# A change to a kernel

A Trainium2 kernel in raw Bass. Each change is traced through the code before it is run; then its result is given, and at the end why.

## The inputs

From the reference program:

~~~python
D_MODEL = 1024
BATCH = 1
SEQ = 512
DEPTH = 1
SSM_HEADS = 16
SSM_HEAD_DIM = 64
SSM_WIDTH = SSM_HEADS * SSM_HEAD_DIM
SSM_GROUPS = 2
SSM_STATE = 128
CONV_WIDTH = 4
CHUNK = 128
CONV_DIM = SSM_WIDTH + 2 * SSM_GROUPS * SSM_STATE
ATT_HEADS = 16
ATT_HEAD_DIM = 64
ATT_WIDTH = ATT_HEADS * ATT_HEAD_DIM
Q_BLOCK = 128
MIX_WIDTH = SSM_WIDTH + ATT_WIDTH
D_FF = 4 * D_MODEL
SPLITS = [SSM_WIDTH,
          SSM_WIDTH + CONV_DIM,
          SSM_WIDTH + CONV_DIM + SSM_HEADS,
          SSM_WIDTH + CONV_DIM + SSM_HEADS + ATT_WIDTH,
          SSM_WIDTH + CONV_DIM + SSM_HEADS + 2 * ATT_WIDTH,
          SSM_WIDTH + CONV_DIM + SSM_HEADS + 3 * ATT_WIDTH]
IN_COLS = SPLITS[-1] + ATT_HEADS
DEEPNORM_ALPHA = (2.0 * DEPTH) ** 0.25
DEEPNORM_BETA = (8.0 * DEPTH) ** -0.25
LN_EPS = 1e-5
RMS_EPS = 1e-5
HEAD_DIM = 64
N_Q_HEADS = 8
N_KV_HEADS = 2
Q_REP = N_Q_HEADS // N_KV_HEADS
ATTN_WIDTH = N_Q_HEADS * HEAD_DIM
KV_WIDTH = N_KV_HEADS * HEAD_DIM
WINDOW = 128
def setup_inputs(seed=0):
    out = dict(first_inputs(seed))
    for name, value in second_inputs(seed + 1).items():
        if name != "x":
            out[name + "_2"] = value
    return out
def setup_inputs(seed=0):
    import zlib
    import numpy as np
    out = dict(_drawn_inputs(seed))
    spreads = {}
    factors = {'conv_b': 6.241,
     'ln1_b': 2.981,
     'ln2_b': 3.117,
     'b_in_2': 3.012,
     'sinks_2': 50.595,
     'ln_v_g_2': 5.92,
     'ln_v_b_2': 25.869,
     'b_spatial_2': 4.199,
     'b_router_2': 3.664,
     'b_gate_2': 8.0,
     'b_up_2': 8.0,
     'b_down_2': 6.376,
     'ln2_b_2': 2.851,
     'b_out_2': 2.905}
    for name, (base, spread) in spreads.items():
        noise = np.random.default_rng([zlib.crc32(name.encode()), seed]).standard_normal(out[name].shape)
        drawn = base * np.exp(spread * noise) if base else spread * noise
        out[name] = __import__('jax').numpy.asarray(drawn.astype(out[name].dtype))
    for name, factor in factors.items():
        out[name] = (out[name] * factor).astype(out[name].dtype)
    return out
~~~

## The kernel

This version passes the check below. Parts that the changes do not touch are left out, as marked.

~~~python
from contextlib import ExitStack
import concourse.bass as bass
from concourse import mybir
F32 = mybir.dt.float32
BF16 = mybir.dt.bfloat16
I32 = mybir.dt.int32
U32 = mybir.dt.uint32
ALU = mybir.AluOpType
ACT = mybir.ActivationFunctionType
AX_X = mybir.AxisListType.X
P = 128
D = 1024
S = 512
T = S // P
KB = D // P
HALF = 512
# ... lines 17 to 27 left out
ALPHA = 2.0 ** 0.25
EPS = 1e-5
NEG = -1e30
EXPERTS = 32
# ... lines 32 to 35 left out
TOP_K = 4
CAP = 64
MAX_SLOTS = S * TOP_K // CAP + EXPERTS - 1
LIST = MAX_SLOTS + 1
# ... lines 40 to 46 left out
def plan_weights(A):
# ... lines 48 to 52 left out
    gates = 0
# ... lines 54 to 77 left out
class Weights:
    def __init__(self, nc, ctx, A):
# ... lines 80 to 82 left out
        self.landed = [ctx.enter_context(nc.semaphore(f"weights_landed{i}")) for i in range(RING)]
# ... lines 84 to 123 left out
    def step(ins):
        count[0] += 1
        ins.then_inc(sem, 1)
        eng.wait_ge(sem, count[0])
    return step
def bc_mid(ap, n):
    return ap.unsqueeze(1).to_broadcast([ap.shape[0], n, ap.shape[-1]])
def bc_last(ap, n):
    return ap.unsqueeze(2).to_broadcast([ap.shape[0], ap.shape[-1], n])
# ... lines 133 to 135 left out
def stage_prepare(nc, A, G):
    with ExitStack() as ctx:
        def sb(name, shape, dt=F32):
            return ctx.enter_context(nc.sbuf_tensor(name, shape, dt))
        sem = G.sem
# ... lines 141 to 152 left out
        ps = G.ps
# ... lines 154 to 283 left out
def stage_streams(nc, A, G):
    with ExitStack() as ctx:
        def sb(name, shape, dt=F32):
            return ctx.enter_context(nc.sbuf_tensor(name, shape, dt))
        sem = G.sem
        ps = G.ps
# ... lines 290 to 301 left out
        gates = sb("gate_rows", [P, 2, HALF])
# ... lines 303 to 523 left out
def stage_mixer(nc, A, G):
# ... lines 525 to 528 left out
    with ExitStack() as ctx:
        def sb(name, shape, dt=F32):
            return ctx.enter_context(nc.sbuf_tensor(name, shape, dt))
        sem = G.sem
        ps = G.ps
        B_PROJ, B_LOG, B_TR, B_X, B_Y, B_PV = 0, 2, 4, 5, 6, 7
# ... lines 535 to 881 left out
        def sem(x):
            return G.sem(f"{name}_{x}")
        self.nc, self.G, self.gain, self.shift = nc, G, gain, shift
        self.u_ok, self.var_ok, self.root_ok = sem("u_ok"), sem("var_ok"), sem("root_ok")
        self.normed, self.step, self.gain_in = sem("normed"), sem("step"), sem("gain_in")
# ... lines 887 to 895 left out
        nc, X = self.nc, self.G.X
# ... lines 897 to 907 left out
        nc, X = self.nc, self.G.X
# ... lines 909 to 913 left out
        nc, X = self.nc, self.G.X
# ... lines 915 to 920 left out
def stage_out(nc, A, G):
    with ExitStack() as ctx:
        def sb(name, shape, dt=F32):
            return ctx.enter_context(nc.sbuf_tensor(name, shape, dt))
        sem = G.sem
        ps = G.ps
# ... lines 927 to 929 left out
        sq_ok, added, ss_done, ss_read, rt_ok, r_ok, scaled = (sem(x) for x in (
# ... lines 931 to 967 left out
        def _(pe):
# ... lines 969 to 985 left out
            def turn_x(t):
                pe.wait_ge(ln.ready, t + 1)
                for k in range(KB):
                    m = nc.tensor.transpose(ps[:, TURN[t][k // 4], (k % 4) * P:(k % 4 + 1) * P], G.X[:, t, k * P:(k + 1) * P],
                                            G.ident[:])
                m.then_inc(turned, 1)
# ... lines 992 to 1060 left out
class SevenProducts:
# ... lines 1062 to 1069 left out
    def product(self, f, name, j):
        return 14 * f + 2 * self.ORDER.index(name) + j + 1
# ... lines 1072 to 1094 left out
def stage_ffn(nc, A, G):
    with ExitStack() as ctx:
        def sb(name, shape, dt=F32):
            return ctx.enter_context(nc.sbuf_tensor(name, shape, dt))
        sem = G.sem
        ps = G.ps
# ... lines 1101 to 1170 left out
        def _(pe):
# ... lines 1172 to 1221 left out
            def turn_x(t):
                pe.wait_ge(ln.ready, t + 1)
                if t >= 2:
                    pe.wait_ge(h_ok, 2 * (t - 1))
                for k in range(KB):
                    m = nc.tensor.transpose(ps[:, 2 * (t % 2) + k // 4, (k % 4) * P:(k % 4 + 1) * P],
                                            G.X[:, t, k * P:(k + 1) * P], G.ident[:])
                m.then_inc(turned, 1)
# ... lines 1230 to 1253 left out
        def _(dve):
# ... lines 1255 to 1298 left out
            def down(g):
                f = 2 * g + 1
                y = lambda name: y_operand(f, name)
                def keep(*names):
                    for name in names if g else ():
                        for j in range(2):
                            rows = kept(name)[:, j, :]
                            dve.wait_ge(seven.done, seven.product(f, name, j))
                            seven.wait_kept(dve, g - 1, name, j)
                            nc.vector.tensor_tensor(rows, rows, bank(f, name, j), ALU.add).then_inc(seven.kept_dve, 1)
                for h in range(2):
                    G.W.wait(dve, ("down", g, h))
                seven.t_first(dve, f, y)
                keep("P1", "P2")
                seven.t_second(dve, f, y)
                keep("P3", "P7", "P6", "P5", "P4")
# ... lines 1315 to 1362 left out
def stage_second(nc, A, G):
    NB = 2 * T
    with ExitStack() as ctx:
        def sb(name, shape, dt=F32):
            return ctx.enter_context(nc.sbuf_tensor(name, shape, dt))
        sem = G.sem
        ps = G.ps
# ... lines 1370 to 1417 left out
        def _(pool):
# ... lines 1419 to 1427 left out
            for n in range(NB):
# ... lines 1429 to 1433 left out
                if n == NB - 2:
                    pool.wait_ge(q["gn_mid"], 1)
                    for i, op in ((0, ALU.mult), (1, ALU.add)):
                        nc.gpsimd.tensor_tensor(g[:], g[:], bc_mid(lnr[:, i, :], T), op).then_inc(q["gn_ok"], 1)
                        pool.wait_ge(q["gn_ok"], i + 1)
        @block.scalar
        def _(act):
# ... lines 1441 to 1444 left out
            for n in range(NB):
# ... lines 1446 to 1452 left out
                x.then_inc(q["exp_ok"], 1)
# ... lines 1454 to 1469 left out
            for b in range(2):
                act.wait_ge(q["sgT_done"], 2 * b + 2)
                nc.scalar.copy(mixT[:, 4 + 2 * b + 1, :], ps[:, 4 + 2 * b + 1, :]).then_inc(q["sgT_ok"], 1)
# ... lines 1473 to 1486 left out
        def _(pe):
# ... lines 1488 to 1523 left out
            def logits(n):
                blk, kv = n // 2, n % 2
                if n:
                    pe.wait_ge(q["exp_ok"], n)
# ... lines 1528 to 1549 left out
            def values(n):
# ... lines 1551 to 1554 left out
                for h in range(4):
                    out = ps[HEAD * (h % 2):HEAD * (h % 2) + HEAD, 6, (h // 2) * P:(h // 2 + 1) * P]
                    first = 0 if blk else 1
# ... lines 1558 to 1561 left out
            def spatial_turned():
# ... lines 1563 to 1565 left out
                nc.tensor.transpose(ps[:, 7, 0:8], bsp_rows[:], G.ident[0:8, 0:8]).then_inc(q["wt_done"], 1)
# ... lines 1567 to 1569 left out
            def spatial_gate():
# ... lines 1571 to 1573 left out
                pe.wait_ge(q["exp_ok"], NB)
# ... lines 1575 to 1609 left out
            def turn_x(t):
                pe.wait_ge(ln.ready, t + 1)
                if t:
                    pe.wait_ge(q["h_ok"], 2 * t)
                for k in range(KB):
                    m = nc.tensor.transpose(ps[:, 4 + k // 4, (k % 4) * P:(k % 4 + 1) * P], G.X[:, t, k * P:(k + 1) * P],
                                            G.ident[:])
                m.then_inc(q["turned"], 1)
# ... lines 1618 to 1639 left out
        def _(dve):
# ... lines 1641 to 1679 left out
            def inverse(n):
                dve.wait_ge(q["esink_ok"], n + 1)
                dve.wait_ge(q["exp_ok"], n + 1)
                sm(nc.vector.tensor_tensor(st[:, 4, :], st[:, 2, :], st[:, 3, :], ALU.add))
                nc.vector.reciprocal(st[:, 5, :], st[:, 4, :]).then_inc(q["rinv_ok"], 1)
# ... lines 1685 to 1687 left out
            def spatial_weights():
                dve.wait_ge(q["wt_done"], 1)
                for h in range(2):
                    nc.vector.tensor_tensor(wspT[:, 4 * h:4 * h + 4, :], ps[:, 4 + h, :].rearrange("p (g n) -> p g n", n=P),
                                            bc_mid(G.tri[:], 4), ALU.mult).then_inc(q["wt_ok"], 1)
                nc.vector.tensor_copy(bsp[:], ps[:, 7, 0:8]).then_inc(q["wt_ok"], 1)
            def gate_mean():
                dve.wait_ge(q["gelu_ok"], T)
                nc.vector.tensor_reduce(gs[:, 0, :], g3, AX_X, ALU.add).then_inc(q["gn_mid2"], 1)
# ... lines 1697 to 1704 left out
            def gate_scaled():
                dve.wait_ge(q["groot_ok"], 1)
                step(nc.vector.reciprocal(gs[:, 3, :], gs[:, 2, :]))
                nc.vector.tensor_tensor(g3, g3, bc_last(gs[:, 3, :], HEAD), ALU.mult).then_inc(q["gn_mid"], 1)
            sm = chain(dve, q["sm_step"])
            for n in range(NB):
# ... lines 1711 to 1721 left out
                first = 0 if n // 2 else 1
# ... lines 1723 to 1745 left out
            def finish(t):
# ... lines 1747 to 1754 left out
                nc.vector.tensor_scalar(mv[:, t, 2:3], mv[:, t, 1:2], EPS, None, ALU.add).then_inc(ln.var_ok, 1)
                nc.vector.scalar_tensor_tensor(out=x, in0=x, scalar=mv[:, t, 0:1], in1=ln.gb[:, 0, :], op0=ALU.subtract,
                                               op1=ALU.mult).then_inc(ln.normed, 1)
                dve.wait_ge(ln.root_ok, t + 1)
# ... lines 1759 to 1773 left out
            dve.wait_ge(ln.gain_in, 32)
# ... lines 1775 to 1786 left out
def stage_route(nc, A, G):
    TK = T * TOP_K
    E = EXPERTS
    ctx = G.stage
    def sb(name, shape, dt=F32):
        return ctx.enter_context(nc.sbuf_tensor(name, shape, dt))
    sem = G.sem
    ps = G.ps
    X = G.experts
    top, idx, neg = G.top, G.top_at, G.neg_top
    iota, rank, steps, tok, tok2, upper, place = G.iota, G.rank, G.steps, G.tok, G.tok2, G.upper, G.place
    idxf = sb("choice_expert", [P, T, TOP_K])
    ex = sb("gate_exp", [P, T, TOP_K])
    gsum = sb("gate_sum", [P, 2, T])
    oh = sb("choice_onehot", [P, TK, E])
    pick = sb("picked", [P, TK, E])
    mem = sb("members", [P, T, E])
# ... lines 1804 to 1811 left out
    colhot = sb("col_onehot", [P, TK, P])
    slothot = sb("slot_token_gate", [P, TK, 2, LIST])
    G.late_tiles = [colhot[:, 4 * n:4 * n + 4, :].rearrange("p a s -> p (a s)") for n in range(4)]
# ... lines 1815 to 1823 left out
    before = sb("slots_before", [E, E])
    Z = sb("slot_places", [E, LIST])
    upto = sb("upto_row", [P, 2, E])
    sef = sb("slot_expertf", [P, LIST])
    new = sb("slot_new", [P, LIST])
# ... lines 1829 to 1841 stand in the diff
        sp.dma_start(X.b_down[:], A["b_down_2"][0]).then_inc(X.down_rows_in, 16)
        X.prefetch(sp)
# ... lines 1844 to 1852 stand in the diff
    def _(act):
        for m, name in enumerate(("b_gate_2", "b_up_2")):
            act.dma_start(X.b_rows[:, m, :], A[name][0]).then_inc(X.rows_in[m], 16)
# ... lines 1856 to 1879 stand in the diff
        pe.wait_ge(tab_ok, 1)
# ... lines 1881 to 1900 stand in the diff
        nc.vector.memset(new[:, 0:1], 0.0)
        step(nc.vector.tensor_copy(idxf[:], idx[:, :, 0:TOP_K]))
        step(nc.vector.tensor_tensor(oh[:], bc_mid(iota[:, 0:E], TK), bc_last(idxf[:].rearrange("p t k -> p (t k)"), E),
# ... lines 1904 to 1918 stand in the diff
                                       op1=ALU.subtract)
        step(nc.vector.tensor_tensor(sq[:], nrow[0:E, :], eye, ALU.mult))
        nc.vector.tensor_scalar(key[:, 0:FIXED], numbers[:, 0:FIXED], -1.0, None, ALU.mult)
        step(nc.vector.tensor_reduce(n_col[:], sq[:], AX_X, ALU.add))
        step(nc.vector.tensor_tensor(sq[:], key[:], eye, ALU.mult))
        step(nc.vector.tensor_reduce(k_col[:], sq[:], AX_X, ALU.add))
        step(nc.vector.tensor_scalar(sq[:], key[:], k_col[:, 0:1], None, ALU.is_gt))
        step(nc.vector.tensor_reduce(r_col[:], sq[:], AX_X, ALU.add))
        step(nc.vector.tensor_scalar(M[:], place[:], r_col[:, 0:1], None, ALU.is_equal))
        step(nc.vector.tensor_tensor(sq[:], M[:], numbers, ALU.mult))
        step(nc.vector.tensor_reduce(p_col[:], sq[:], AX_X, ALU.add))
# ... lines 1930 to 1936 stand in the diff
            x = nc.vector.tensor_tensor(pick4[:, t], oh4[:, t], bc_mid(ps[:, 1, t * E:(t + 1) * E], TOP_K), ALU.mult)
        dve.wait_ge(hop, 1)
        nc.vector.tensor_scalar(before[:], ps[0:E, 6, 0:E], p_col[:, 0:1], n_col[:, 0:1], ALU.is_gt, ALU.mult)\
            .then_inc(before_ok, 1)
        step(x)
        step(nc.vector.tensor_reduce(sel[:], pick[:], AX_X, ALU.add))
        dve.wait_ge(hop, 2)
# ... lines 1944 to 1953 stand in the diff
        choice_gates = G.gates[:].rearrange("p t k -> p (t k)")
        for h in range(2):
            at = slice(8 * h, 8 * h + 8)
            nc.vector.tensor_tensor(colhot[:, at, :], bc_mid(rank[:], 8), bc_last(col[:, at], P), ALU.is_equal)
            step(nc.vector.tensor_tensor(slothot[:, at, 0, :], bc_mid(iota[:, 0:LIST], 8), bc_last(sl[:, at], LIST),
                                         ALU.is_equal))
            step(nc.vector.tensor_tensor(slothot[:, at, 1, :], slothot[:, at, 0, :], bc_last(choice_gates[:, at], LIST),
# ... lines 1961 to 1974 left out
        dve.wait_ge(hop, 4)
        step(nc.vector.tensor_scalar(sef[:], ps[:, 7, 4 * E:4 * E + LIST], float(E - 1), None, ALU.min))
        nc.vector.tensor_scalar(G.slot_bias[:], sef[:], 2.0 * KB, None, ALU.mult)
        nc.vector.tensor_scalar(G.slot_need[:], sef[:], 16.0, 16.0, ALU.mult, ALU.add)
# ... lines 1979 to 1987 stand in the diff
class Experts:
    MATS = 3
    PARTS = 4
    B_BIAS = 2
    def __init__(self, nc, ctx, A, G):
        self.nc, self.A = nc, A
        self.ring = ctx.enter_context(nc.sbuf_tensor("expert_ring", [P, self.MATS + 1, KB, D], F32))
        self.bias_T = ctx.enter_context(nc.sbuf_tensor("expert_bias_T", [P, EXPERTS * 2 * KB], F32))
# ... lines 1996 to 1999 left out
        self.xg = ctx.enter_context(nc.sbuf_tensor("slot_x", [P, HALF], F32))
        self.ids = ctx.enter_context(nc.sbuf_tensor("slot_ids", [P, 1], I32))
        self.down_rows_in = ctx.enter_context(nc.semaphore("down_bias_rows_in"))
        self.share_T = ctx.enter_context(nc.sbuf_tensor("gate_matrix_T", [EXPERTS, S], F32))
        self.landed = [[ctx.enter_context(nc.semaphore(f"expert_landed{m}_{c}")) for c in range(self.PARTS)]
                       for m in range(self.MATS)]
    def load(self, sp, m, c, e, place=None):
        w = self.A[("w_gate_2", "w_up_2", "w_down_2")[m]][0]
        k0, nk = c * KB // self.PARTS, KB // self.PARTS
        src = w[bass.ds(e, 1), k0 * P:(k0 + nk) * P, :].rearrange("a (p k) n -> p (a k) n", p=P)
        sp.dma_start(self.ring[:, m if place is None else place, k0:k0 + nk, :], src).then_inc(self.landed[m][c], 16)
    def bias_product(self, ps, t, b):
        for h in range(2):
            x = self.nc.tensor.matmul(ps[:, b + h, :], self.share_T[:, t * P:(t + 1) * P],
                                      self.b_down[:, h * HALF:(h + 1) * HALF], start=True, stop=True)
        return x
    def turn_bias(self, pe, ps, m):
        pe.wait_ge(self.rows_in[m], 16)
        for k in range(KB):
            rows = paired_rows(self.b_rows[:, m, (k % 2) * HALF:(k % 2 + 1) * HALF], k // 2)
            x = self.nc.tensor.matmul(ps[:, self.B_BIAS, (m * KB + k) * EXPERTS:(m * KB + k + 1) * EXPERTS],
                                      rows, self.place_onehot[:], start=True, stop=True)
        return x
# ... lines 2023 to 2026 left out
def stage_experts(nc, A, G):
    X = G.experts
    PARTS = X.PARTS
    ctx = G.stage
    def sb(name, shape, dt=F32):
        return ctx.enter_context(nc.sbuf_tensor(name, shape, dt))
    sem = G.sem
    ps = G.ps
    xg, ids = X.xg, X.ids
    xTg = sb("slot_xT_gate", [P, 4, P])
    gate_tok, up_tok, y = G.late_tiles[0:3]
    gt, up, sg = (x.rearrange("p (k c) -> p k c", c=CAP) for x in G.late_tiles[3:6])
    hT, xTu = (x.rearrange("p (j n) -> p j n", n=P) for x in G.late_tiles[6:8])
# ... lines 2040 to 2046 stand in the diff
    final_hot = [G.hT[:, m, :] for m in range(2)]
    y_last = gate_tok
    away, final_at = sb("tile_starts", [P, T]), sb("final_token_at", [P, 2, T])
# ... lines 2050 to 2056 stand in the diff
    stats = sb("ln2b_stats", [P, T, 2, 6])
    mv = sb("ln2b_mv", [P, T, 4])
    gain_shift = G.hT[:, 4:8, :].rearrange("p (a k) s -> p a (k s)", a=2)
    moved = [sem(f"ex_gate_moved{c}") for c in range(PARTS)]
    used = [[sem(f"ex_{x}_used{c}") for c in range(PARTS)] for x in ("gate", "up", "down")]
    q["g_done"], q["u_done"], q["d_done"] = (x[PARTS - 1] for x in used)
    B_G, B_U, B_D, B_X, B_GT, B_UT = 0, 1, 2, 3, 4, 5
    lower, higher = slice(0, CAP), slice(CAP, P)
    block = G.block
    def loop(eng, body, ending=None):
# ... lines 2067 to 2073 left out
    def need(eng, i):
        src = G.slot_need[0:1, i:i + 1] if isinstance(i, int) else G.slot_need[0:1, bass.ds(i, 1)]
        return eng.value_load(src, min_val=16, max_val=16 * EXPERTS)
    @block.sync
    def _(sp):
# ... lines 2079 to 2081 left out
        sp.wait_ge(G.list_ok, 1)
# ... lines 2083 to 2097 left out
        for a, name in enumerate(("ln2_g_2", "ln2_b_2")):
            sp.dma_start(gain_shift[:, a, :], A[name][0:1, :].to_broadcast([P, D])).then_inc(q["gain_in"], 16)
        for t in range(T):
            sp.wait_ge(q["scaled"], t + 1)
            sp.dma_start(A["out"][0, t * P:(t + 1) * P, :], G.X[:, t, :]).then_inc(q["out_done"], 16)
        sp.wait_ge(q["out_done"], 16 * T)
    @block.gpsimd
    def _(pool):
# ... lines 2106 to 2109 left out
        def gather(i):
            at = slice(i, i + 1) if isinstance(i, int) else bass.ds(i, 1)
            nc.gpsimd.tensor_copy(ids[:], G.slot_tokens[:, at]).then_inc(q["ids_ok"], 1)
            pool.wait_ge(q["ids_ok"], i + 1)
            hold(i)
            nc.gpsimd.indirect_dma_start(xg[:], None, G.h_dram[:, :], bass.IndirectOffsetOnAxis(ids[:, 0:1], 0))\
                .then_inc(G.xg_in, 16)
        def body(i, first):
            pool.wait_ge(q["x_turned"], i + 1)
            gather(i + 1)
        nc.gpsimd.memset(tick[:, 0:2], 0.0).then_inc(q["tick_ok"], 1)
        pool.wait_ge(q["tick_ok"], 1)
# ... lines 2122 to 2127 stand in the diff
        pool.wait_ge(G.xg_in, last * 16 + 32)
        for c in range(PARTS):
            pool.wait_ge(moved[c], last)
        pool.wait_ge(G.y_out, before * 32)
        nc.gpsimd.tensor_tensor(tick[:, 2:3], tick[:, 0:1], tick[:, 0:1], ALU.add).then_inc(q["stored"], 1)
        pool.wait_ge(q["stored"], 1)
        for n in range(T * TOP_K):
            if n == KB:
                pool.wait_ge(q["g_done"], last + 1)
                nc.gpsimd.tensor_tensor(tick[:, 2:3], tick[:, 0:1], tick[:, 0:1], ALU.add).then_inc(q["stored"], 1)
                pool.wait_ge(q["stored"], 2)
# ... lines 2139 to 2141 left out
    def _(act):
# ... lines 2143 to 2148 left out
        def x_for_gate(i):
            act.wait_ge(q["x_turned"], i + 1)
            nc.scalar.copy(flat(xTg), ps[:, B_X, :]).then_inc(q["xg_ok"], 1)
        def x_for_up(i):
            nc.scalar.copy(flat(xTu), ps[:, B_X, :]).then_inc(q["xu_ok"], 1)
        def gate_copy(i):
            act.wait_ge(q["g_done"], i + 1)
            if not (isinstance(i, int) and i == 0):
                act.wait_ge(q["g_turned"], i)
            nc.scalar.copy(side_by_side(gate_tok), paired(ps[:, B_G, :])).then_inc(q["g_copied"], 1)
        def up_copy(i):
            act.wait_ge(q["u_done"], i + 1)
            if not (isinstance(i, int) and i == 0):
                act.wait_ge(q["u_turned"], i)
            nc.scalar.copy(side_by_side(up_tok), paired(ps[:, B_U, :])).then_inc(q["u_copied"], 1)
        def sigmoid(i):
            act.wait_ge(q["g_clamped"], i + 1)
            nc.scalar.activation(sg, gt, ACT.Sigmoid, scale=1.702).then_inc(q["sg_ok"], 1)
        def store(i):
            act.wait_ge(q["y_ok"], i + 1)
# ... lines 2169 to 2171 left out
        def move_gate(i):
            at = G.slot_source[0:1, i:i + 1] if isinstance(i, int) else G.slot_source[0:1, bass.ds(i, 1)]
            source = act.value_load(at, min_val=0, max_val=3 * KB * D)
            landed = need(act, i)
            flat_ring = X.ring[:].rearrange("p m k n -> p (m k n)")
            size = KB * D // PARTS
            for c in range(PARTS):
                act.wait_ge(X.landed[0][c], landed)
                nc.scalar.copy(flat_ring[:, c * size:(c + 1) * size], flat_ring[:, bass.ds(source + c * size, size)])\
                    .then_inc(moved[c], 1)
        def body(i, first):
            gate_copy(i)
            x_for_gate(i + 1)
            move_gate(i + 1)
            if not (isinstance(i, int) and i == 0):
                store(i - 1)
# ... lines 2188 to 2199 stand in the diff
            up_copy(i)
        loop(act, body, ending)
        nc.scalar.activation(tick[:, 3:4], tick[:, 0:1], ACT.Sqrt).then_inc(q["root_ok"], 1)
        for t in range(T):
            act.wait_ge(q["var_ok"], t + 1)
            nc.scalar.activation(mv[:, t, 2:3], mv[:, t, 2:3], ACT.Sqrt).then_inc(q["root_ok"], 1)
    @block.tensor
    def _(pe):
# ... lines 2208 to 2212 left out
        def turn_x(i, prologue=False):
            pe.wait_ge(G.xg_in, i * 16 + 16)
            if not prologue:
                pe.wait_ge(q["xu_ok"], i)
            turn(xg, B_X, "x_turned")
        def turn_gate(i):
            pe.wait_ge(q["g_copied"], i + 1)
            if not (isinstance(i, int) and i == 0):
                pe.wait_ge(q["g_biased"], i)
            turn(gate_tok, B_GT, "g_turned")
        def turn_up(i):
            pe.wait_ge(q["u_copied"], i + 1)
            if not (isinstance(i, int) and i == 0):
                pe.wait_ge(q["u_biased"], i)
            turn(up_tok, B_UT, "u_turned")
        def product(lhs, bank, m, parts, landed, slot=None):
            for c in parts:
                if slot is None:
                    pe.wait_ge(X.landed[m][c], landed)
                else:
                    pe.wait_ge(moved[c], slot)
                for k in range(c * KB // PARTS, (c + 1) * KB // PARTS):
                    for h in range(2):
                        x = nc.tensor.matmul(ps[h * CAP:(h + 1) * CAP, bank, :],
                                             lhs[:, k % 4, (k // 4) * CAP:(k // 4 + 1) * CAP],
                                             X.ring[:, m, k, h * HALF:(h + 1) * HALF],
                                             start=(k == 0), stop=(k == KB - 1))
                x.then_inc(used[m][c], 1)
# ... lines 2241 to 2276 stand in the diff
            for h in range(2):
                rows = slice(h * CAP, (h + 1) * CAP)
                m = nc.tensor.matmul(ps[:, SUMS[t] + h, :], hot[rows, t * P:(t + 1) * P], rows_from[rows, :],
                                     start=start, stop=stop)
            return m
        def gathered(t):
            for k in range(TOP_K):
# ... lines 2284 to 2289 left out
        pe.wait_ge(q["bias_added"], T)
        pe.wait_ge(q["y_ok"], last)
# ... lines 2292 to 2294 left out
        pe.wait_ge(q["g_biased"], last + 1)
        pe.wait_ge(q["u_biased"], last + 1)
        from_slot(0, y, final_hot[1], True, False)
        pe.wait_ge(q["y_ok"], last + 1)
# ... lines 2299 to 2305 left out
    def _(dve):
# ... lines 2307 to 2312 left out
        def gate(i):
            cols = columns(i, 0)
            dve.wait_ge(q["g_turned"], i + 1)
            nc.vector.tensor_tensor(gt, turned_product(B_GT), cols, ALU.add).then_inc(q["g_biased"], 1)
            dve.wait_ge(q["g_biased"], i + 1)
# ... lines 2318 to 2332 left out
        def result(i, first, to=y):
            dve.wait_ge(q["d_done"], i + 1)
            if not first and to is y:
                dve.wait_ge(G.y_out, i * 32)
            at = slice(i, i + 1) if isinstance(i, int) else bass.ds(i, 1)
            nc.vector.tensor_scalar(to, ps[:, B_D, :], G.slot_gates[:, at], None, ALU.mult).then_inc(q["y_ok"], 1)
        def add_bias(t):
            dve.wait_ge(G.bias_sum, t + 1)
            x = G.X[:, t, :].rearrange("p (h n) -> p h n", h=2)
            b = BIAS_BANKS[t]
            nc.vector.scalar_tensor_tensor(out=x, in0=x, scalar=ALPHA, in1=ps[:, b:b + 2, :], op0=ALU.mult, op1=ALU.add)\
                .then_inc(q["bias_added"], 1)
        def body(i, first):
            hidden(i - 1)
            result(i - 1, first)
# ... lines 2348 to 2358 stand in the diff
        for m in range(2):
            nc.vector.tensor_scalar(final_at[:, m, :], away[:], G.slot_place[:, bass.ds(last - m, 1)], None, ALU.add)\
                .then_inc(at_ok, 1)
        for m in range(2):
            dve.wait_ge(at_ok, m + 1)
            nc.vector.tensor_tensor(final_hot[m].rearrange("p (t n) -> p t n", n=P), bc_mid(G.iota[:], T),
                                    bc_last(final_at[:, m, :], P), ALU.is_equal).then_inc(hot_ok, 1)
        step = chain(dve, q["step"])
        def add_rows(t):
            x = G.X[:, t, :]
            for k in range(TOP_K):
                dve.wait_ge(row_in[t * TOP_K + k], 16)
                step(nc.vector.tensor_tensor(x, x, plain(t * TOP_K + k), ALU.add))
        dve.wait_ge(q["bias_added"], T)
# ... lines 2373 to 2376 left out
        dve.wait_ge(q["gain_in"], 32)
        for t in range(T):
# ... lines 2379 to 2386 left out
            nc.vector.tensor_scalar(mv[:, t, 2:3], mv[:, t, 1:2], EPS, None, ALU.add).then_inc(q["var_ok"], 1)
            nc.vector.scalar_tensor_tensor(out=x, in0=x, scalar=mv[:, t, 0:1], in1=gain_shift[:, 0, :], op0=ALU.subtract,
                                           op1=ALU.mult).then_inc(q["centred"], 1)
            dve.wait_ge(q["root_ok"], t + 2)
            step(nc.vector.reciprocal(mv[:, t, 3:4], mv[:, t, 2:3]))
            dve.wait_ge(q["centred"], t + 1)
            nc.vector.scalar_tensor_tensor(out=x, in0=x, scalar=mv[:, t, 3:4], in1=gain_shift[:, 1, :], op0=ALU.mult,
                                           op1=ALU.add).then_inc(q["scaled"], 1)
def make_shared(nc, ctx, A):
    def sb(name, shape, dt=F32):
        return ctx.enter_context(nc.sbuf_tensor(name, shape, dt))
    def sem(name):
        return ctx.enter_context(nc.semaphore(name))
    G = Shared()
    G.ps = ctx.enter_context(nc.psum_tensor("banks", [P, 8, HALF], F32))
    G.ident, G.tri, G.strict, G.ones, G.late = (sb(x, [P, P]) for x in ("ident", "tri", "strict", "ones", "late"))
    G.ident_bf, G.causal_bf, G.before_bf = (sb(x, [P, P], BF16) for x in ("ident_bf", "causal_bf", "before_bf"))
    G.pcol = sb("param_cols", [P, P])
    G.mod2 = sb("mod2_cols", [P, 2 * KB])
    G.c_act = sb("c_act", [P, KB])
    G.hT = sb("hT", [P, KB, S])
    G.sums_dram = nc.dram_tensor("running_sums", [32, S], F32)
    G.h_dram = nc.dram_tensor("h_halves", [2 * S, HALF], F32)
    G.y_dram = nc.dram_tensor("expert_rows", [LIST * CAP, D], F32)
    G.h_out, G.y_out, G.y_zeroed = sem("h_out"), sem("y_out"), sem("y_zeroed")
    G.sums_out, G.decays_ok, G.dtf_in = sem("sums_out"), sem("decays_ok"), sem("dtf_in")
    G.gate_bias_in, G.xg_in = sem("gate_bias_in"), sem("xg_in")
    G.router_in = sem("router_in")
# ... lines 2415 to 2417 left out
        G.stage = ctx
        G.block = ctx.enter_context(nc.Block())
        stage_route(nc, A, G)
        stage_experts(nc, A, G)
def run_stage(nc, A, G, stage, last=False):
    with ExitStack() as ctx:
        made = []
        def sem(name):
            made.append(ctx.enter_context(nc.semaphore(name)))
            return made[-1]
        G.sem = sem
# ... lines 2429 to 2435 left out
def build(nc, A):
    with ExitStack() as ctx:
        G = make_shared(nc, ctx, A)
        def sbc(c, name, shape, dt=F32):
            return c.enter_context(nc.sbuf_tensor(name, shape, dt))
        with ExitStack() as first:
            G.W = Weights(nc, first, A)
            with ExitStack() as gates:
# ... lines 2444 to 2458 left out
                G.X = ctx.enter_context(nc.sbuf_tensor("X", [P, T, D], F32, side="right"))
# ... lines 2460 to 2469 left out
            G.iota, G.rank, G.steps, G.tok, G.tok2, G.upper, G.place = (
                ctx.enter_context(nc.sbuf_tensor("route_" + name, shape, F32, side="right"))
# ... lines 2472 to 2475 left out
        G.gates = sbc(ctx, "choice_gates", [P, T, TOP_K])
        G.choice_row = sbc(ctx, "choice_row", [P, T * TOP_K], I32)
        G.slot_tokens = sbc(ctx, "slot_tokens", [P, LIST], I32)
        G.slot_bias = sbc(ctx, "slot_bias_at", [P, LIST], I32)
        G.slot_need = sbc(ctx, "slot_need", [P, LIST], I32)
        G.end_slot = sbc(ctx, "end_slot", [P, EXPERTS], I32)
        G.slot_gates = sbc(ctx, "slot_gates", [P, LIST])
        G.slot_place = sbc(ctx, "slot_token_place", [P, LIST])
        G.order = sbc(ctx, "expert_order", [P, EXPERTS], I32)
        G.slot_source = sbc(ctx, "slot_source", [P, LIST], I32)
        G.last_slot = sbc(ctx, "last_slot", [P, 2], I32)
# ... lines 2487 to 2513 left out
~~~

## The check

Each version is built for the chip and then run in the instruction-level simulator with its race detector on. The run must end, and the outputs must be finite and agree with the reference within bounds. A version can fail by a data race, a semaphore race, a deadlock, NaN or inf, wrong values, a read of memory that it has not written, or a refusal by the build. The simulator fills memory that was never written with NaN and refuses most reads of bytes that still belong to an earlier tile.

## Change 1, to the kernel above

~~~diff
--- before.py
+++ after.py
@@ -1829,13 +1829,19 @@
     names = "step exp_ok mem_ok cnt_done hot_ok hot_used list_done".split()
     q = {x: sem("rt_" + x) for x in names}
     share = sb("gate_matrix", [P, T, E])
+    others, first_at = sb("not_in_first", [P, T]), sb("first_slot_at", [P, T])
+    first_hot = G.hT[:, 4, :].rearrange("p (t s) -> p t s", t=T)
+    others_ok, first_hot_ok, first_listed, first_ids_ok = (sem("rt_" + x) for x in (
+        "not_in_first_ok", "first_hot_ok", "first_listed", "first_ids_ok"))
     place_list_ok = G.place_list_ok = sem("rt_token_place_ok")
-    place_ok, tab_ok, before_ok, Z_ok, hop, list_ok, ids_ok = (sem("rt_" + x) for x in (
-        "place_ok", "tab_ok", "before_ok", "slot_places_ok", "hop", "list_ok", "ids_ok"))
-    G.list_ok = list_ok
-    share_ok, share_turned, tables_ok = (sem("rt_" + x) for x in ("share_ok", "share_turned", "gate_matrix_T_ok"))
+    place_ok, tab_ok, before_ok, Z_ok, hop, list_ok = (sem("rt_" + x) for x in (
+        "place_ok", "tab_ok", "before_ok", "slot_places_ok", "hop", "list_ok"))
+    G.list_ok, G.list_done = list_ok, q["list_done"]
+    G.share_turned = share_turned = sem("rt_share_turned")
+    share_ok, tables_ok = (sem("rt_" + x) for x in ("share_ok", "gate_matrix_T_ok"))
     G.share_T_ok = tables_ok
     G.bias_sum = sem("rt_bias_sum")
+    bias_turned = G.bias_turned = sem("rt_bias_turned")
     block = G.block
     @block.sync
     def _(sp):
@@ -1844,9 +1850,7 @@
     @block.gpsimd
     def _(pool):
         pool.wait_ge(G.h_out, 16 * T)
-        pool.wait_ge(list_ok, 1)
-        nc.gpsimd.tensor_copy(X.ids[:], G.slot_tokens[:, 0:1]).then_inc(ids_ok, 1)
-        pool.wait_ge(ids_ok, 1)
+        pool.wait_ge(first_ids_ok, 1)
         nc.gpsimd.indirect_dma_start(X.xg[:], None, G.h_dram[:, :], bass.IndirectOffsetOnAxis(X.ids[:, 0:1], 0))\
             .then_inc(G.xg_in, 16)
     @block.scalar
@@ -1856,24 +1860,21 @@
         for t in range(T):
             nc.scalar.activation(ex[:, t, :], top[:, t, 0:TOP_K], ACT.Exp, bias=neg[:, t:t + 1],
                                  accum_out=gsum[:, 0, t:t + 1]).then_inc(q["exp_ok"], 1)
-        act.wait_ge(share_turned, 1)
-        nc.scalar.copy(X.share_T[:], ps[0:E, 5, :]).then_inc(tables_ok, 1)
-        act.wait_ge(tables_ok, 1)
     @block.tensor
     def _(pe):
         pe.wait_ge(q["mem_ok"], 1)
-        for t in range(T):
-            m = nc.tensor.matmul(ps[:, 2, 0:E], G.ones[:], mem[:, t, :], start=(t == 0), stop=(t == T - 1))
-        m.then_inc(q["cnt_done"], 1)
         for t in range(T):
             for b in range(t):
                 nc.tensor.matmul(ps[:, 1, t * E:(t + 1) * E], G.ones[:], mem[:, b, :], start=(b == 0), stop=False)
             m = nc.tensor.matmul(ps[:, 1, t * E:(t + 1) * E], G.strict[:], mem[:, t, :], start=(t == 0), stop=True)
         m.then_inc(q["cnt_done"], 1)
-        pe.wait_ge(share_ok, 1)
         for t in range(T):
-            x = nc.tensor.transpose(ps[0:E, 5, t * P:(t + 1) * P], share[:, t, :], G.ident[:])
-        x.then_inc(share_turned, 1)
+            m = nc.tensor.matmul(ps[:, 2, 0:E], G.ones[:], mem[:, t, :], start=(t == 0), stop=(t == T - 1))
+        m.then_inc(q["cnt_done"], 1)
+        pe.wait_ge(first_hot_ok, 1)
+        for t in range(T):
+            m = nc.tensor.matmul(ps[:, 3, 0:1], first_hot[:, t, :], tok2[:, t:t + 1], start=(t == 0), stop=(t == T - 1))
+        m.then_inc(first_listed, 1)
         one = G.ones[0:E, :]
         pe.wait_ge(place_ok, 1)
         nc.tensor.matmul(ps[:, 6, 0:E], one, diag[:], start=True, stop=True).then_inc(hop, 1)
@@ -1881,20 +1882,23 @@
         nc.tensor.matmul(ps[:, 7, 0:2 * E], one, tab[:].rearrange("p a e -> p (a e)"), start=True, stop=True)
         nc.tensor.matmul(ps[0:E, 7, 2 * E:2 * E + 1], tab[:, 0, :], G.ones[0:E, 0:1], start=True, stop=True)\
             .then_inc(hop, 1)
+        X.turn_bias(pe, ps, 0)
         pe.wait_ge(before_ok, 1)
         nc.tensor.matmul(ps[:, 6, 2 * E:3 * E], one, before[:], start=True, stop=True).then_inc(hop, 1)
         pe.wait_ge(Z_ok, 1)
         nc.tensor.matmul(ps[:, 7, 4 * E:4 * E + LIST], one, Z[:], start=True, stop=True).then_inc(hop, 1)
-        pe.wait_ge(tables_ok, 1)
-        pe.wait_ge(X.down_rows_in, 16)
-        X.bias_product(ps, 0, 4).then_inc(G.bias_sum, 1)
-        X.bias_product(ps, 1, 0).then_inc(G.bias_sum, 1)
+        X.turn_bias(pe, ps, 1).then_inc(bias_turned, 1)
+    def list_products(pe):
+        pe.wait_ge(share_ok, 1)
+        for t in range(T):
+            x = nc.tensor.transpose(ps[0:E, 5, t * P:(t + 1) * P], share[:, t, :], G.ident[:])
+        x.then_inc(share_turned, 1)
         for c in range(TK):
             pe.wait_ge(q["hot_ok"], c // 8 + 1)
-            x = nc.tensor.matmul(ps[:, 3, 0:2 * LIST], colhot[:, c, :],
+            x = nc.tensor.matmul(ps[:, 4, 0:2 * LIST], colhot[:, c, :],
                                  slothot[:, c].rearrange("p a s -> p (a s)"), start=(c == 0), stop=(c == TK - 1))
         x.then_inc(q["list_done"], 1)
-        X.turn_bias(pe, ps, 0)
+    G.list_products = list_products
     @block.vector
     def _(dve):
         step = chain(dve, q["step"])
@@ -1904,15 +1908,19 @@
                                      ALU.is_equal))
         nc.vector.tensor_reduce(mem[:], oh[:].rearrange("p (t k) e -> p t e k", k=TOP_K), AX_X, ALU.add)\
             .then_inc(q["mem_ok"], 1)
-        dve.wait_ge(q["exp_ok"], T)
-        step(nc.vector.reciprocal(gsum[:, 1, :], gsum[:, 0, :]))
-        step(nc.vector.tensor_tensor(G.gates[:], ex[:], bc_last(gsum[:, 1, :], TOP_K), ALU.mult))
-        step(nc.vector.tensor_tensor(pick[:], oh[:], bc_last(G.gates[:].rearrange("p t k -> p (t k)"), E), ALU.mult))
-        nc.vector.tensor_reduce(share[:], pick[:].rearrange("p (t k) e -> p t e k", k=TOP_K), AX_X, ALU.add)\
-            .then_inc(share_ok, 1)
+        dve.wait_ge(q["mem_ok"], 1)
+        nc.vector.tensor_scalar(others[:], mem[:, :, 0], -float(2 * S), float(2 * S), ALU.mult, ALU.add).then_inc(others_ok, 1)
+        dve.wait_ge(others_ok, 1)
         dve.wait_ge(q["cnt_done"], 1)
+        step(nc.vector.tensor_tensor(first_at[:], ps[:, 1, 0:T * E].rearrange("p (t e) -> p t e", e=E)[:, :, 0], others[:],
+                                     ALU.add))
+        nc.vector.tensor_tensor(first_hot, bc_mid(rank[:], T), bc_last(first_at[:], P), ALU.is_equal)\
+            .then_inc(first_hot_ok, 1)
+        dve.wait_ge(q["cnt_done"], 2)
         step(nc.vector.tensor_tensor(cmpn[:], bc_last(ps[:, 2, 0:E], MOST - 1), bc_mid(steps[:], E), ALU.is_gt))
         step(nc.vector.tensor_reduce(nrow[:], cmpn[:], AX_X, ALU.add))
+        dve.wait_ge(first_listed, 1)
+        nc.vector.tensor_scalar(X.ids[:], ps[:, 3, 0:1], upper[:, 0:1], None, ALU.add).then_inc(first_ids_ok, 1)
         step(nc.vector.tensor_scalar(nrow[:], nrow[:], 1.0, None, ALU.add))
         eye, numbers, own = G.ident[0:E, 0:E], iota[0:E, 0:E], tok[0:E, 0:1]
         nc.vector.scalar_tensor_tensor(out=key[:], in0=nrow[0:E, :], scalar=float(E), in1=numbers, op0=ALU.mult,
@@ -1930,7 +1938,6 @@
         nc.vector.tensor_scalar(diag[:], eye, p_col[:, 0:1], None, ALU.mult).then_inc(place_ok, 1)
         nc.vector.tensor_scalar(tab[:, 0, :], numbers, p_col[:, 0:1], n_col[:, 0:1], ALU.is_ge, ALU.mult)
         nc.vector.tensor_scalar(tab[:, 1, :], M[:], own, None, ALU.mult).then_inc(tab_ok, 1)
-        dve.wait_ge(q["cnt_done"], 2)
         oh4 = oh[:].rearrange("p (t k) e -> p t k e", k=TOP_K)
         pick4 = pick[:].rearrange("p (t k) e -> p t k e", k=TOP_K)
         for t in range(T):
@@ -1944,10 +1951,17 @@
         nc.vector.tensor_copy(upto[:], ps[:, 7, 0:2 * E].rearrange("p (a e) -> p a e", e=E))
         step(nc.vector.tensor_copy(u_col[:], ps[0:E, 7, 2 * E:2 * E + 1]))
         nc.vector.tensor_scalar(Z[:], iota[0:E, 0:LIST], u_col[:, 0:1], None, ALU.is_ge).then_inc(Z_ok, 1)
+        dve.wait_ge(q["exp_ok"], T)
+        step(nc.vector.reciprocal(gsum[:, 1, :], gsum[:, 0, :]))
+        step(nc.vector.tensor_tensor(G.gates[:], ex[:], bc_last(gsum[:, 1, :], TOP_K), ALU.mult))
+        step(nc.vector.tensor_tensor(pick[:], oh[:], bc_last(G.gates[:].rearrange("p t k -> p (t k)"), E), ALU.mult))
+        nc.vector.tensor_reduce(share[:], pick[:].rearrange("p (t k) e -> p t e k", k=TOP_K), AX_X, ALU.add)\
+            .then_inc(share_ok, 1)
         step(nc.vector.tensor_tensor(cmpp[:], bc_last(sel[:], MOST - 1), bc_mid(steps[:], TK), ALU.is_ge))
         step(nc.vector.tensor_reduce(over[:], cmpp[:], AX_X, ALU.add))
         nc.vector.scalar_tensor_tensor(out=col[:], in0=over[:], scalar=-float(CAP), in1=sel[:], op0=ALU.mult, op1=ALU.add)
         dve.wait_ge(hop, 3)
+        dve.wait_ge(share_ok, 1)
         step(nc.vector.tensor_tensor(pick[:], oh[:], bc_mid(ps[:, 6, 2 * E:3 * E], TK), ALU.mult))
         step(nc.vector.tensor_reduce(sl[:], pick[:], AX_X, ALU.add))
         step(nc.vector.tensor_tensor(sl[:], sl[:], over[:], ALU.add))
@@ -1979,9 +1993,9 @@
         step(nc.vector.tensor_tensor(new[:, 1:], sef[:, 1:], sef[:, 0:LIST - 1], ALU.subtract))
         nc.vector.tensor_scalar(G.slot_source[:], new[:], float(3 * KB * D), None, ALU.mult)
         dve.wait_ge(q["list_done"], 1)
-        nc.vector.tensor_copy(G.slot_gates[:], ps[:, 3, LIST:2 * LIST])
-        nc.vector.tensor_scalar(G.slot_place[:], ps[:, 3, 0:LIST], 0.5, None, ALU.mult).then_inc(place_list_ok, 1)
-        nc.vector.tensor_scalar(G.slot_tokens[:], ps[:, 3, 0:LIST], upper[:, 0:1], None, ALU.add).then_inc(list_ok, 1)
+        nc.vector.tensor_copy(G.slot_gates[:], ps[:, 4, LIST:2 * LIST])
+        nc.vector.tensor_scalar(G.slot_place[:], ps[:, 4, 0:LIST], 0.5, None, ALU.mult).then_inc(place_list_ok, 1)
+        nc.vector.tensor_scalar(G.slot_tokens[:], ps[:, 4, 0:LIST], upper[:, 0:1], None, ALU.add).then_inc(list_ok, 1)
 def paired_rows(src, j):
     half = src[:, (j // 2) * 2 * P:(j // 2 + 1) * 2 * P]
     return half.rearrange("p (n k) -> p k n", k=2)[:, j % 2, :]
@@ -2040,7 +2054,7 @@
     tick = sb("tick", [1, 4])
     names = ("tick_ok ids_ok x_turned xg_ok xu_ok g_copied u_copied g_turned u_turned g_biased g_clamped sg_ok gated "
              "u_biased u_clamped hT_ok bias_added "
-             "y_ok stored bias_turned bias_ok gain_in var_ok root_ok centred scaled step out_done").split()
+             "y_ok stored bias_ok gain_in var_ok root_ok centred scaled step out_done").split()
     q = {x: sem("ex_" + x) for x in names}
     held = sem("ex_held")
     row_in = [sem(f"ex_row_in{c}") for c in range(T * TOP_K)]
@@ -2050,7 +2064,7 @@
     away_ok, at_ok, hot_ok, summed, merged = (sem("ex_" + x) for x in (
         "tile_starts_ok", "final_token_ok", "final_hot_ok", "tile_summed", "tile_merged"))
     SUMS = (4, 2, 6, 0)
-    BIAS_BANKS = (4, 0, 6, 6)
+    BIAS_BANKS = (6, 4, 6, 4)
     BY_DVE = 2
     def plain(n):
         return X.ring[:, X.MATS, n, :] if n < KB else X.ring[:, 0, n - KB, :]
@@ -2122,6 +2136,7 @@
         nc.gpsimd.memset(tick[:, 2:3], 0.0).then_inc(held, 1)
         nc.gpsimd.memset(tick[:, 3:4], 0.0).then_inc(q["ids_ok"], 1)
         pool.wait_ge(q["x_turned"], 1)
+        pool.wait_ge(G.list_ok, 1)
         gather(1)
         last = loop(pool, body)
         before = pool.value_load(G.last_slot[0:1, 1:2], min_val=EXPERTS - 2, max_val=MAX_SLOTS - 2)
@@ -2188,12 +2203,21 @@
             sigmoid(i)
             up_copy(i)
             x_for_up(i + 1)
-        act.wait_ge(q["bias_turned"], 1)
+        act.wait_ge(G.bias_turned, 1)
         nc.scalar.copy(X.bias_T[:].rearrange("p (e q) -> p q e", q=2 * KB),
                        ps[:, X.B_BIAS, :].rearrange("p (q e) -> p q e", e=EXPERTS)).then_inc(q["bias_ok"], 1)
         x_for_gate(0)
+        act.wait_ge(G.share_turned, 1)
+        nc.scalar.copy(X.share_T[:], ps[0:EXPERTS, 5, :]).then_inc(G.share_T_ok, 1)
+        act.wait_ge(G.list_done, 1)
         x_for_up(0)
-        body(0, True)
+        gate_copy(0)
+        act.wait_ge(G.list_ok, 1)
+        move_gate(1)
+        sigmoid(0)
+        up_copy(0)
+        x_for_gate(1)
+        x_for_up(1)
         def ending(i):
             gate_copy(i)
             sigmoid(i)
@@ -2241,36 +2265,43 @@
         def down(i, landed, free):
             pe.wait_ge(q["hT_ok"], i + 1)
             if isinstance(i, int) and i == 0:
-                pe.wait_ge(q["bias_ok"], 1)
+                pe.wait_ge(q["bias_added"], T)
             if free:
                 pe.wait_ge(q["y_ok"], i)
             product(hT, B_D, 2, range(PARTS), landed)
         def body(i, first):
-            zero = isinstance(i, int) and i == 0
             now = need(pe, i)
-            before = None if zero else need(pe, i - 1)
+            before = need(pe, i - 1)
             pe.wait_ge(q["xg_ok"], i + 1)
-            if not zero:
-                pe.wait_ge(q["g_copied"], i)
-            product(xTg, B_G, 0, range(PARTS // 2), now, None if zero else i)
-            if not zero:
-                turn_up(i - 1)
+            pe.wait_ge(q["g_copied"], i)
+            product(xTg, B_G, 0, range(PARTS // 2), now, i)
+            if first:
+                pe.wait_ge(q["bias_added"], T)
+            turn_up(i - 1)
             turn_x(i + 1)
-            product(xTg, B_G, 0, range(PARTS // 2, PARTS), now, None if zero else i)
-            if not zero:
-                down(i - 1, before, not first)
+            product(xTg, B_G, 0, range(PARTS // 2, PARTS), now, i)
+            down(i - 1, before, not first)
             turn_gate(i)
             pe.wait_ge(q["xu_ok"], i + 1)
-            if not zero:
-                pe.wait_ge(q["u_copied"], i)
+            pe.wait_ge(q["u_copied"], i)
             product(xTu, B_U, 1, range(PARTS), now)
-        X.turn_bias(pe, ps, 1).then_inc(q["bias_turned"], 1)
-        pe.wait_ge(G.place_list_ok, 1)
-        X.bias_product(ps, 2, 6).then_inc(G.bias_sum, 1)
-        pe.wait_ge(q["bias_added"], 3)
-        X.bias_product(ps, 3, 6).then_inc(G.bias_sum, 1)
         turn_x(0, True)
-        body(0, True)
+        pe.wait_ge(q["xg_ok"], 1)
+        product(xTg, B_G, 0, range(PARTS), 16)
+        G.list_products(pe)
+        pe.wait_ge(X.down_rows_in, 16)
+        pe.wait_ge(G.share_T_ok, 1)
+        pe.wait_ge(G.list_ok, 1)
+        X.bias_product(ps, 0, BIAS_BANKS[0]).then_inc(G.bias_sum, 1)
+        turn_gate(0)
+        pe.wait_ge(q["xu_ok"], 1)
+        product(xTu, B_U, 1, range(PARTS), 16)
+        pe.wait_ge(q["g_biased"], 1)
+        X.bias_product(ps, 1, BIAS_BANKS[1]).then_inc(G.bias_sum, 1)
+        for t in range(2, T):
+            pe.wait_ge(q["bias_added"], t - 1)
+            X.bias_product(ps, t, BIAS_BANKS[t]).then_inc(G.bias_sum, 1)
+        turn_x(1)
         last = loop(pe, body)
         turn_up(last)
         def from_slot(t, rows_from, hot, start, stop):
@@ -2348,11 +2379,13 @@
             dve.wait_ge(q["hT_ok"], i)
             gate(i)
         dve.wait_ge(G.h_out, 16 * T)
-        for t in range(T):
-            add_bias(t)
+        dve.wait_ge(G.list_ok, 1)
         nc.vector.tensor_scalar(away[:], G.iota[:, 0:T], -float(P), None, ALU.mult).then_inc(away_ok, 1)
+        add_bias(0)
         dve.wait_ge(q["bias_ok"], 1)
         gate(0)
+        for t in range(1, T):
+            add_bias(t)
         last = loop(dve, body)
         dve.wait_ge(away_ok, 1)
         dve.wait_ge(G.place_list_ok, 1)
~~~

### Trace

1. Hunks in order.
   - Route names: adds `others`, `first_at` (32 bytes a partition), `first_hot` over `G.hT[:, 4, :]`, and new semaphores.
   - Pool: the first gather waits `first_ids_ok`.
   - ACT: the share copy leaves route.
   - PE: bank 1 counts before bank 2; new bank 3 column; `turn_bias` 0 and 1 in bank 2; list products go to bank 4, inside a function.
   - DVE: `others`, `first_at`, `first_hot`, `X.ids` added; gates and `share` moved later; list reads from bank 4.
   - Experts: `BIAS_BANKS = (6, 4, 6, 4)`; pool waits `list_ok`; ACT prologue rewritten; PE slot 0 unrolled; DVE interleaves `add_bias` and `gate(0)`.

2. Counts. `cnt_done` reaches 1 after bank 1 and 2 after bank 2, both from PE. DVE waits 1 before reading `ps[:, 1, ...]` and 2 before `ps[:, 2, 0:E]`. The Trainium skill (TensorE) states matmuls complete in program order, so 1 means bank 1. PE then writes bank 2 while DVE reads bank 1, which are different banks. Closed.

3. Does `first_at` select the right tokens? For a member `others` is -1024+1024 = 0; for a non-member it is 1024. Adding the expert 0 prefix gives 0, 1, ... for members and at least 1024 otherwise. `rank`, compared with slot-local positions in `colhot`, therefore matches only members 0 to 63. Shapes: `first_hot` is [128, 4, 128], and `bc_mid(rank[:], T)` and `bc_last(first_at[:], P)` are the same. `mem_ok`, `others_ok` and the `step` cover the DVE read-after-writes.

4. Is the bank 3 result what the list gives? The list adds `upper` to its token sum, and `slot_place` multiplies that sum by 0.5, so the sum carries twice the token. The new product uses `tok2[:, t:t+1]` over the four tiles, then adds `upper`. Empty positions give 0 plus `upper`, as in the list. The allocation shape of `tok2` and its other use are left out; one column per tile fits the name but is not printed.

5. Is slot 0 always expert 0? Each `nrow` is a count plus 1, so place 0 owns slot 0 and `slot_need[0]` is 16. The constant 16 in the new product agrees. `key[:, 0:FIXED]` is overwritten with fixed numbers, giving those experts static ranks. The `place` table and `prefetch` are left out, so that place 0 is expert 0 is not fully printed, but the static keys point to it.

6. `first_hot` lies in `G.hT`. The later printed writer of this range is the `gain_shift` DMA, issued after `sp.wait_ge(G.list_ok, 1)`. PE's read ends at `first_listed`, DVE waits on it before `X.ids`, and DVE raises `list_ok` later. Closed against that writer.

7. `X.ids`: DVE writes, `first_ids_ok` releases pool, the gather reads. Pool rewrites `ids` in `gather(1)` after `x_turned` 1, which follows `xg_in` 16. `slot_tokens` is now covered by pool's new `list_ok` wait. The tick memset makes `ids_ok` 1, and `gather(1)` waits for 2. Closed.

8. Bank 2: DVE's `cmpn` read is finished before `place_ok`. `turn_bias(pe, ps, 0)` follows `tab_ok`. It needs the place one-hot; `M` was stepped before `p_col`, hence before `tab_ok`. The attribute's definition is left out. Each matmul starts and stops alone, so no partial sum is open in that bank. ACT reads after `bias_turned`.
   Does `down(0)` overwrite bank 2 before ACT has copied it? It no longer waits `bias_ok`, but it waits `bias_added` 4, and DVE waits `bias_ok` before `gate(0)` and `add_bias(1)`. Closed transitively.

9. Bank 3: `turn_x(0)` waits `xg_in` 16, which follows DVE's `X.ids` read. `x_for_gate(0)` reads it while list products use bank 4, so no collision. `turn_x(1)` waits `xu_ok` 1, after both ACT reads.

10. Banks 4 to 7. List products occupy `ps[:, 4, 0:128]`; DVE's last read there raises `list_ok`, and PE waits on it before `turn_gate(0)`. Bias 0 uses 6 and 7 after the same wait, past DVE's reads of `before`, `sef` and the picks. Bias 1 uses 4 and 5: `g_biased` 1 frees bank 4, `share_T_ok` frees bank 5. Bias 2 waits `bias_added` 1 for 6 and 7; bias 3 waits 2 for 4 and 5. On the first body `turn_up` waits `bias_added` 4, freeing bank 5. All conflicts close.

11. Late tiles. `x_for_up(0)` and `gate_copy(0)` write tiles aliasing route's one-hots. ACT first waits `list_done` 1, raised by the last of 16 list products, so PE has finished reading. DVE writes `gt` after its own `list_ok`. Tiles 4 to 7 are assigned in left-out lines; DVE's large one-hot work precedes `hot_ok` and so `list_done`. `x_for_gate(0)`, before that wait, writes only its own tile `xTg`.

12. Moved DVE block. `pick` is reduced into `sel` under `step` before being rewritten for the shares; the added `dve.wait_ge(share_ok, 1)` precedes its next rewrite. `G.gates` is stepped before `choice_gates` uses it. Closed.

13. Deadlock walk.
   - PE: `turn_x(0)`, then `xg_ok` 1, which ACT gives after `bias_turned` and `x_turned` 1.
   - Gate product 0, list products (all DVE inputs come earlier), then `share_T_ok` from ACT. `list_ok` comes from DVE after `list_done`.
   - PE gives bias 0; `turn_gate(0)` needs `g_copied` 1, which ACT gives after `x_for_up(0)` with `g_done` 1.
   - Up product 0 needs `xu_ok` 1. DVE: `add_bias(0)`, `gate(0)`, then biases 1 to 3 alternate with PE.
   - ACT: `move_gate(1)` needs weights only, then `sigmoid(0)`, `up_copy(0)`, then `x_for_gate(1)` needs `x_turned` 2 from `turn_x(1)`. PE's route there needs nothing of ACT beyond these. SP's loads are partly left out; their printed signals `used` and `moved` are still raised.
   No cycle appears.

14. Buffers across slots. `x_for_gate(1)` rewrites `xTg` after `g_done` 1; `x_for_up(1)` rewrites `xTu` after `u_done` 1; `move_gate(1)` overwrites ring place 0 after `g_done` 1. In `body(1)` the waits before the first gate product are `xg_ok` 2, `g_copied` 1 and `moved` 1, all supplied. A middle trip such as i = 10 keeps its old order, and the ending is unchanged.

15. No certain fault is found. The riskiest new access is the first gather from a list that assumes expert 0; static keys and the old `slot_need` value support it, while `place` and the width of `tok2` remain unseen. The riskiest bank reuse is bias 1 in bank 4, closed by `pe.wait_ge(q["g_biased"], 1)`. The forecast is a pass, with wrong values as the leading alternative.

Verdict before the run: it passes the check (chance of passing: 80 in 100).

### Result

The version passed the check. It also gave the right result on a Trainium2 chip.

## Why change 1 passed

A near version failed with a data race:

~~~text
PsumBankConflict: PSUM bank conflict (core 0): PE WRITE(banks) and the earlier DVE READ(banks) both use PSUM bank 7, partitions 0-31, and nothing orders them: the earlier instruction is DVE instruction #1190 and engine PE is only synchronized with DVE instructions through #1175.
Prior Instruction I-7065 : DVE TensorScalarPtr wait:S[rt_hop]>=4 out=[dt.float32@slot_expertf_set:[[64, 128], [1, 64]]] in=[dt.float32@banks_set+3712:[[4096, 128], [1, 64]], 31] op0=AluOpType.min reverse0=False op1=AluOpType.bypass reverse1=False apply_transpose=False is_tensor_scalar_addr=False is_scalar_tensor_tensor=False is_tensor_tensor_scan=False negate_second_output=False  update:S[rt_step]++1
[cut]
~~~

From that version to this one (the hunks that bear on the fault; 4 others are left out):

~~~diff
--- before.py
+++ after.py
@@ -1896,5 +1896,5 @@
         for c in range(TK):
             pe.wait_ge(q["hot_ok"], c // 8 + 1)
-            x = nc.tensor.matmul(ps[:, 7, 8 * E:8 * E + 2 * LIST], colhot[:, c, :],
+            x = nc.tensor.matmul(ps[:, 4, 0:2 * LIST], colhot[:, c, :],
                                  slothot[:, c].rearrange("p a s -> p (a s)"), start=(c == 0), stop=(c == TK - 1))
         x.then_inc(q["list_done"], 1)
@@ -1994,7 +1994,7 @@
         nc.vector.tensor_scalar(G.slot_source[:], new[:], float(3 * KB * D), None, ALU.mult)
         dve.wait_ge(q["list_done"], 1)
-        nc.vector.tensor_copy(G.slot_gates[:], ps[:, 7, 8 * E + LIST:8 * E + 2 * LIST])
-        nc.vector.tensor_scalar(G.slot_place[:], ps[:, 7, 8 * E:8 * E + LIST], 0.5, None, ALU.mult).then_inc(place_list_ok, 1)
-        nc.vector.tensor_scalar(G.slot_tokens[:], ps[:, 7, 8 * E:8 * E + LIST], upper[:, 0:1], None, ALU.add).then_inc(list_ok, 1)
+        nc.vector.tensor_copy(G.slot_gates[:], ps[:, 4, LIST:2 * LIST])
+        nc.vector.tensor_scalar(G.slot_place[:], ps[:, 4, 0:LIST], 0.5, None, ALU.mult).then_inc(place_list_ok, 1)
+        nc.vector.tensor_scalar(G.slot_tokens[:], ps[:, 4, 0:LIST], upper[:, 0:1], None, ALU.add).then_inc(list_ok, 1)
 def paired_rows(src, j):
     half = src[:, (j // 2) * 2 * P:(j // 2 + 1) * 2 * P]
~~~

The exposed place is the accumulation in `list_products`. PE passes `share_ok` and both values of `hot_ok` while DVE is still working in route. After raising `hot_ok`, DVE waits for `hop` 4 and reads bank 7 for `sef`, and it reaches `list_done` only later. Nothing makes the list matmuls wait for that read.

The line that keeps it right is `x = nc.tensor.matmul(ps[:, 4, 0:2 * LIST], colhot[:, c, :],`. In this phase no printed DVE instruction reads bank 4 before `list_done`.

The near version wrote `ps[:, 7, 8 * E:8 * E + 2 * LIST]`. Its message names the PE write and the DVE read of `banks_set+3712`. That offset is 7 * 512 + 128, the `4 * E` column of bank 7, and the instruction waits `rt_hop` >= 4. The columns are disjoint, but the Trainium skill (PSUM) says to guard by bank and quadrant, and the message applies the bank rule.

Bank 7 is next written by bias product 0. That comes behind `pe.wait_ge(G.list_ok, 1)`, which DVE raises after the `sef` read. In bank 4 the list is followed by `turn_gate(0)`, behind the same `list_ok` wait, and then by bias 1, behind `pe.wait_ge(q["g_biased"], 1)`.

The trace in hindsight. The forecast was right. Step 10 decided it, with step 13 for progress. One clause of step 9 is false: `x_for_gate(0)` does not read bank 3 while the list products run. PE waits `pe.wait_ge(q["xg_ok"], 1)` before `product(xTg, B_G, 0, range(PARTS), 16)`, and `G.list_products(pe)` comes after that, so the copy has ended by then. The verdict on bank 3 still holds. Recounted: `LIST` is 64, so the list spans 128 columns of bank 4, and `bias_added` reaches 4.

Step 10 asks who frees bank 4 after the list. It does not ask what DVE reads while the list is being accumulated, which is what broke the near version. Its "All conflicts close" leaves banks 0 and 1 untested; `pe.wait_ge(G.list_ok, 1)` stands before the first bank 1 product.

Steps 3, 4, 5, 8 and 11 rest partly on left-out definitions: `rank`, `tok2`, `place`, `place_onehot` and the later `late_tiles`. The correct result settles the doubts on `tok2` and on expert 0 in slot 0 for the tested inputs.

To carry over. When matmuls move earlier and overlap another engine's work, list every read or write that engine still makes of the target PSUM bank up to its wait on the moved matmuls themselves (here `list_done`; the wait for `hop` 4 is on earlier PE work and orders nothing against the list matmuls), and compare whole banks per quadrant rather than columns.
